# A change to a kernel

A Trainium2 kernel in Tile. Each change is traced through the code before it is run; then its result is given, and at the end why.

## The inputs

From the reference program:

~~~python
D_MODEL = 2048
BATCH = 1
SEQ = 256
DEPTH = 2
ATTN_HEADS = 8
ATTN_HEAD_DIM = 128
REL_BUCKETS = 32
REL_MAX_DISTANCE = 2048
SSD_HEADS = 16
SSD_HEAD_DIM = 64
SSD_INNER = SSD_HEADS * SSD_HEAD_DIM
SSD_GROUPS = 2
SSD_STATE = 128
SSD_CONV = 4
SSD_CHUNK = 256
SSD_CONV_DIM = SSD_INNER + 2 * SSD_GROUPS * SSD_STATE
MOBA_HEADS = ATTN_HEADS
MOBA_WIDTH = MOBA_HEADS * ATTN_HEAD_DIM
MOBA_BLOCK = 256
MOBA_TOPK = 3
MOBA_Q_CHUNK = 32
NSA_Q_HEADS = ATTN_HEADS
NSA_KV_HEADS = 2
NSA_GROUP = NSA_Q_HEADS // NSA_KV_HEADS
NSA_WIDTH = NSA_Q_HEADS * ATTN_HEAD_DIM
NSA_KV_WIDTH = NSA_KV_HEADS * ATTN_HEAD_DIM
NSA_CMP_BLOCK = 32
NSA_CMP_STRIDE = 16
NSA_SEL_BLOCK = 64
NSA_SEL_TOPN = 16
NSA_WINDOW = 512
NSA_Q_CHUNK = 128
RET_HEADS = 8
RET_KEY_DIM = 128
RET_VALUE_DIM = 128
RET_WIDTH = RET_HEADS * RET_VALUE_DIM
RET_CHUNK = 256
ROPE_BASE = 10000.0
FFN_DIM = 5632
FFN_CONV = 3
MIX_WIDTH = SSD_INNER + MOBA_WIDTH
SEQ_MULTIPLE = 256
LN_EPS = 1e-5
NEG = -1e30
~~~

The reference program's inputs, by name, type and shape:

~~~text
x: float32 [1, 256, 2048]
rel_bias: float32 [32, 8]
ev_w_in: float32 [1, 2048, 5648]
ev_conv_w: float32 [1, 4, 1536]
ev_conv_b: float32 [1, 1536]
ev_dt_bias: float32 [1, 16]
ev_a_log: float32 [1, 16]
ev_d_skip: float32 [1, 16]
ev_norm_w: float32 [1, 1024]
ev_w_out: float32 [1, 2048, 2048]
od_w_in: float32 [1, 2048, 6680]
od_cmp_pe: float32 [1, 2, 32, 128]
od_cmp_w1: float32 [1, 2, 4096, 128]
od_cmp_w2: float32 [1, 2, 128, 128]
od_w_out: float32 [1, 2048, 2048]
ffn_w_up: float32 [2, 2048, 11264]
ffn_conv_w: float32 [2, 3, 5632]
ffn_conv_b: float32 [2, 5632]
ffn_w_down: float32 [2, 5632, 2048]
ln_g: float32 [2, 2, 2048]
ln_b: float32 [2, 2, 2048]
~~~

## The kernel

This version passes the check below. Parts that the changes do not touch are left out, as marked.

~~~python
import math
from contextlib import ExitStack
import numpy as np
import concourse.bass as bass
import concourse.tile as tile
from concourse import mybir
F32 = mybir.dt.float32
F32R = mybir.dt.float32r
AF = mybir.ActivationFunctionType
OP = mybir.AluOpType
PSUM = bass.MemoryType.PSUM
DRAM = bass.MemoryType.DRAM
T = 256
DM = 2048
KT = DM // 128
FF = 5632
FT = FF // 128
H = 8
EPS = 1e-5
ALPHA = 4.0 ** 0.25
SCALE = 128.0 ** -0.5
BIG = 1e30
NCMP = 15
AHEAD = 3
EV_Z, EV_XS, EV_B, EV_C, EV_DT, EV_Q, EV_K, EV_V = 0, 1024, 2048, 2304, 2560, 2576, 3600, 4624
OD_Q, OD_KC, OD_VC, OD_KS, OD_VS, OD_KW, OD_VW, OD_G, OD_RQ, OD_RK, OD_RV, OD_RG = (
    0, 1024, 1280, 1536, 1792, 2048, 2304, 2560, 2584, 3608, 4632, 5656)
def cols(*parts):
    return [(a, n) for a, n in parts]
def jobs():
    out = []
    dt, v = EV_DT, EV_V
    out += [("ev_in", "A", cols((dt, 16), (v, 336)), KT), ("ev_in", "A", cols((v + 336, 344)), KT),
            ("ev_in", "A", cols((v + 680, 344)), KT)]
    for c in (EV_B, EV_C, *(EV_XS + 256 * i for i in range(4)), *(EV_Z + 256 * i for i in range(4))):
        out.append(("ev_in", "B", cols((c, 256)), KT))
    for i in range(4):
# ... lines 38 to 44 stand in the diff
    out += [("cmp0", "C", cols((0, 256)), 16), ("od_in", "B", cols((OD_KW, 256)), KT), ("cmp1", "C", cols((0, 256)), 16)]
    out += [("od_in", "B", cols((OD_Q + 256 * i, 256)), KT) for i in range(4)]
    for i in range(4):
        out += [("od_in", "B", cols((OD_RQ + 256 * i, 256)), KT), ("od_in", "B", cols((OD_RK + 256 * i, 256)), KT)]
    out += out_jobs("od_out", KT)
    out += ffn_jobs(1)
    return out
def out_jobs(src, nk):
# ... lines 53 to 64 stand in the diff
        self.tc, self.nc, self.pool, self.slabs, self.done = tc, tc.nc, pool, [], 0
        at = {k: 0 for k in streams}
        self.first = []
        for src, kind, parts, nk in jobs():
            width = sum(n for _, n in parts)
            self.first.append(len(self.slabs))
            for m in slab_sizes(kind, nk):
                self.slabs.append((streams[src], at[src], kind, m, width))
# ... lines 73 to 79 stand in the diff
        n = m * width
        raw = self.pool.tile([128, 1024], F32, name="wraw", bufs=4)
        nc.sync.dma_start(raw[:, :n], bass.AP(tensor=ap.tensor, offset=ap.offset + off, ap=[[n, 128], [1, n]]))
# ... lines 83 to 90 stand in the diff
        self.ready[i] = (hi[:, :n].rearrange("p (k c) -> p k c", k=m), lo[:, :n].rearrange("p (k c) -> p k c", k=m))
    def pump(self, n, pin=False):
        while self.done < min(n, len(self.slabs)):
            self.prep(self.done, pin)
            self.done += 1
    def get(self, i):
        self.pump(max(i + 1, min(i + AHEAD + 1, self.limit)))
        return self.ready.pop(i)
# ... lines 99 to 112 stand in the diff
    with ExitStack() as ctx:
        consts = ctx.enter_context(tc.tile_pool(name="consts", bufs=1))
        keep = ctx.enter_context(tc.tile_pool(name="keep", bufs=1))
        wpool = ctx.enter_context(tc.tile_pool(name="weights", bufs=4))
        acc_pool = ctx.enter_context(tc.tile_pool(name="acc", bufs=2, space=PSUM))
        ps_pool = ctx.enter_context(tc.tile_pool(name="ps", bufs=4, space=PSUM))
        dram = ctx.enter_context(tc.tile_pool(name="scratch", bufs=1, space=DRAM))
        Trunk(tc, nc, I, out, consts, keep, wpool, acc_pool, ps_pool, dram, taps, stop).run()
class Trunk:
    def __init__(self, tc, nc, I, out, consts, keep, wpool, acc_pool, ps_pool, dram, taps, stop):
        self.tc, self.nc, self.I, self.out = tc, nc, I, out
        self.consts, self.keep, self.acc_pool, self.ps_pool, self.dram = consts, keep, acc_pool, ps_pool, dram
# ... lines 125 to 127 left out
        self.fill = Fill()
        self.applies = []
    def ps(self, name="ps"):
        return self.ps_pool.tile([128, 512], F32, name="ps")
    def split(self, hi, lo, src):
        self.nc.scalar.activation(hi, src, AF.Copy)
        self.nc.vector.tensor_tensor(lo, src, hi.bitcast(F32), op=OP.subtract)
    def tap(self, name, ap):
        if name in self.taps:
            self.nc.sync.dma_start(self.taps[name], ap)
    def apply_to(self, k):
        while self.applies and self.applies[0][0] < k:
            self.applies.pop(0)[1]()
    def group_b(self, act, evacs, drain=None):
        nc, w = self.nc, self.w
        first = w.first[self.job]
# ... lines 144 to 155 stand in the diff
            m = w.slabs[s][3]
            if s == (None if drain is None else first + drain):
                self.fill.flush()
            self.apply_to(k0 + m + 2)
            hi, lo = w.get(s)
# ... lines 161 to 200 stand in the diff
        parts = [(dst, acc, tmp)]
        if isinstance(acc, list):
            parts = [(dst[:, i:i + 1, :], a[:, None, :], tmp[:, i:i + 1, :]) for i, a in enumerate(acc)]
        for d, a, t in parts:
            nc.scalar.activation(t, a[:, :, 256:], AF.Copy, scale=sign)
        for d, a, t in parts:
            if sign == 1.0:
                nc.vector.tensor_tensor(d, a[:, :, :256], t, op=OP.add)
            else:
                nc.vector.scalar_tensor_tensor(d, a[:, :, :256], sign, t, op0=OP.mult, op1=OP.add)
    def out_proj(self, act, pool, idx, room):
        nc, r, w = self.nc, self.r, self.w
        sacc, qacc = room
        st = self.ps()
        early = pool.tile([128, 4], F32, name="lne", bufs=1)
        def evac(g):
            def go(acc):
                rg = r[:, 2 * g:2 * g + 2, :]
                nc.vector.tensor_tensor(rg, acc[:, :, :256], rg, op=OP.add)
                nc.vector.tensor_tensor(rg, acc[:, :, 256:], rg, op=OP.add)
                if g == 0:
                    nc.scalar.activation(qacc, rg, AF.Square)
                else:
                    sq = pool.tile([128, 2, 256], F32, name="tmp", bufs=2)
                    nc.scalar.activation(sq, rg, AF.Square)
                    nc.vector.tensor_tensor(sacc, r[:, 0:2, :] if g == 1 else sacc, rg, op=OP.add)
                    nc.vector.tensor_tensor(qacc, qacc, sq, op=OP.add)
            return go
        def evac_one(k):
            def go(acc):
                rk = r[:, k, :]
                nc.vector.tensor_tensor(rk, acc[:, 0, :256], rk, op=OP.add)
                nc.vector.tensor_tensor(rk, acc[:, 0, 256:], rk, op=OP.add)
                sq = pool.tile([128, 2, 256], F32, name="tmp", bufs=2)[:, 0, :]
                nc.scalar.activation(sq, rk, AF.Square)
                if k == 14:
                    nc.vector.tensor_tensor(sacc[:, 0, :], sacc[:, 0, :], rk, op=OP.add)
# ... lines 238 to 245 stand in the diff
                    self.norm(pool, idx, early, late)
            return go
# ... lines 248 to 258 stand in the diff
        for i, p in enumerate(parts):
            for t in range(2):
                self.nc.tensor.matmul(st[:, 2 * i + t:2 * i + t + 1], p[:, t * 128:(t + 1) * 128], self.inv_dm,
                                      start=True, stop=True)
    def norm(self, pool, idx, early, late):
        nc, r, x = self.nc, self.r, self.x
        last = idx == 3
        s = pool.tile([128, 8], F32, name="lnst", bufs=1)
        nc.vector.tensor_tensor(s[:, 0:4], late[:, 0:4], early, op=OP.add)
        bc = [self.ps() for _ in range(2)]
        def spread(i, c):
            for t in range(2):
                nc.tensor.transpose(bc[i][:, t * 128:(t + 1) * 128], s[:, c + t:c + t + 1].to_broadcast([128, 128]),
# ... lines 272 to 274 left out
        nc.vector.tensor_tensor(s[:, 4:6], s[:, 2:4], s[:, 4:6], op=OP.subtract)
        nc.vector.tensor_scalar(s[:, 4:6], s[:, 4:6], 0.0, EPS, op0=OP.max, op1=OP.add)
        nc.gpsimd.tensor_tensor(out=s[:, 6:8], in0=s[:, 4:6], in1=self.mhalf[:, 0:2], op=OP.pow)
        if not last:
            self.w.pump(self.w.limit + 1, pin=True)
        mu = pool.tile([128, 2, 256], F32, name="tmp", bufs=2)[:, 0, :]
        if last:
            nc.scalar.activation(mu, bc[0][:, :256], AF.Copy)
        def centre(k):
            if k < KT:
                if last and k % 3 == 2:
                    nc.gpsimd.tensor_tensor(out=r[:, k, :], in0=r[:, k, :], in1=mu, op=OP.subtract)
# ... lines 287 to 292 left out
        def scale(k):
            if k < KT:
                nc.vector.scalar_tensor_tensor(r[:, k, :], r[:, k, :], g[:, k:k + 1], bc[1][:, :256], op0=OP.mult,
                                               op1=OP.mult)
        def apply(k):
# ... lines 298 to 306 left out
            hi = x[:, k, :256]
# ... lines 308 to 315 left out
    def load_consts(self):
        nc, I, C = self.nc, self.I, self.consts
# ... lines 318 to 351 left out
    def bias_scratch(self):
        nc = self.nc
        self.scr = self.dram.tile([8, 384], F32, name="scr")
        with self.tc.tile_pool(name="bias0", bufs=1) as P:
# ... lines 356 to 362 left out
            nc.vector.scalar_tensor_tensor(vv, ps[:8, :384], -1.0 / SCALE, mk, op0=OP.mult, op1=OP.add)
            nc.sync.dma_start(self.scr, vv)
    def load_bias(self, pool, tmp_pool):
# ... lines 366 to 368 left out
        for a in range(4):
            t = tmp_pool.tile([128, 2, 256], F32, name="tmp", bufs=2)
# ... lines 371 to 373 left out
    def softmax(self, P, S, nb0, nb1, w0, w1, z, stat, j):
        nc = self.nc
        mn = P.tile([128, 2], F32, name="mn", bufs=4)
        for i, (c, n, nb) in enumerate(((0, w0, nb0), (w0, w1, nb1))):
            nc.vector.tensor_tensor_reduce(out=z[:, c:c + n], in0=S[:, c:c + n], in1=nb, scale=SCALE, scalar=3e38,
                                           op0=OP.add, op1=OP.min, accum_out=mn[:, i:i + 1])
# ... lines 380 to 386 stand in the diff
    def attn_steps(self, P, y, ct, h, branches, gate=None, cmp=None):
        nc = self.nc
        st = {}
        nbr = len(branches)
        ncol = 2 * nbr + (2 if cmp else 0)
        def scores():
            stat = P.tile([128, 8], F32, name="stat", bufs=4)
            st["stat"], st["z"] = stat, []
            for b, (q, k, _) in enumerate(branches):
                S = self.ps()
                nc.tensor.matmul(S[:, 0:128], q[:, 0:128], k[:, 0:128], start=True, stop=True)
                nc.tensor.matmul(S[:, 128:384], q[:, 128:256], k, start=True, stop=True)
                if b == 0 and cmp:
                    kc = cmp[0]
                    nc.tensor.matmul(S[:, 384:391], q[:, 0:128], kc[:, 0:7], start=True, stop=True)
                    nc.tensor.matmul(S[:, 391:406], q[:, 128:256], kc, start=True, stop=True)
                z = P.tile([128, 384], F32, name="z", bufs=self.zbufs)
                self.softmax(P, S, self.nb[:, h, 128:256], self.nb[:, h, :], 128, 256, z, stat, 2 * b)
                st["z"].append(z)
                if b == 0 and cmp:
                    zc = P.tile([128, 22], F32, name="zc", bufs=4)
                    self.softmax(P, S[:, 384:406], self.nb[:, h, 159:256:16], self.nb[:, h, 31:256:16], 7, 15, zc,
                                 stat, 2 * nbr)
                    st["zc"] = zc
        def normalise():
            stat = st["stat"]
# ... lines 413 to 459 left out
    def even(self):
        nc, x = self.nc, self.x
        with ExitStack() as ctx:
# ... lines 463 to 466 left out
            xs = P.tile([128, 8, 256], F32, name="xs")
            bc = P.tile([128, 4, 256], F32, name="bc")
            zs = P.tile([128, 8, 256], F32, name="zs")
# ... lines 470 to 475 left out
            self.group_a(x, ev_dtv)
            self.group_a(x, ev_v(336))
            self.group_a(x, ev_v(680))
            def ev_xbc(dst, ct, i):
                def go(acc):
                    pad = pads[i % 2]
                    self.sum_halves(P, pad[:, :, 3:259], acc)
                    for j in range(2):
                        w = self.ecw[:, ct + j, :]
                        nc.scalar.activation(dst[:, j, :], pad[:, j, 3:259], AF.Identity, scale=w[:, 3:4],
                                             bias=self.ecb[:, ct + j:ct + j + 1])
                        for t in range(3):
                            nc.vector.scalar_tensor_tensor(dst[:, j, :], pad[:, j, t:t + 256], w[:, t:t + 1],
                                                           dst[:, j, :], op0=OP.mult, op1=OP.add)
                    nc.scalar.activation(dst, dst, AF.Silu)
                return go
            with self.tc.tile_pool(name="pads", bufs=1) as PP:
# ... lines 493 to 495 left out
                self.group_b(x, [ev_xbc(bc[:, 0:2, :], 8, 0)])
                self.group_b(x, [ev_xbc(bc[:, 2:4, :], 10, 1)])
                for i in range(4):
                    self.group_b(x, [ev_xbc(xs[:, 2 * i:2 * i + 2, :], 2 * i, i)])
            def ev_z(i):
# ... lines 501 to 520 stand in the diff
                    self.group_b(x, [lambda acc: self.sum_halves(P, q, acc, -1.0)])
                    self.group_b(x, [lambda acc: self.sum_halves(P, k, acc)])
                    heads = []
                    for j in range(2):
                        h = 2 * i + j
                        heads.append(self.attn_steps(
                            P2, y, 8 + h, h,
                            [(q[:, j, :], k[:, j, :], lambda t, h=h: V[:, t, h * 128:(h + 1) * 128])]))
                    self.pair(heads)
                self.out_proj(y, P, 0, (bc[:, 0:2], bc[:, 2:4]))
                self.tap("y", y.bitcast(F32))
    def ssd_steps(self, P, y, dt, xs, bc, zs, mask):
# ... lines 533 to 537 left out
        steps = []
        def softplus():
# ... lines 540 to 546 left out
            nc.vector.tensor_scalar(z, e, 2.0, None, op0=OP.add)
# ... lines 548 to 567 left out
        def cb(g):
            def go():
                ps = self.ps()
                B, C = bc[:, g, :], bc[:, 2 + g, :]
                nc.tensor.matmul(ps[:, 0:256], B[:, 0:128], C, start=True, stop=True)
                nc.tensor.matmul(ps[:, 256:384], B[:, 128:256], C[:, 128:256], start=True, stop=True)
                nc.vector.tensor_tensor(cbm[:, g, :], ps[:, 0:384], mask, op=OP.mult)
            return go
        def turn(t, half):
            def go():
                ps = self.ps()
                for j in range(4):
                    nc.tensor.transpose(ps[:, j * 128:(j + 1) * 128], xs[:, 4 * half + j, t * 128:(t + 1) * 128],
                                        self.ident)
                d = dt[:, t, 8 * half:8 * half + 8]
                nc.vector.tensor_tensor(xdt[:, t, half * 512:(half + 1) * 512].rearrange("p (h e) -> p h e", h=8),
                                        ps.rearrange("p (h e) -> p h e", h=8),
                                        d[:, :, None].to_broadcast([128, 8, 64]), op=OP.mult)
            return go
        st = {}
        def decay(h):
            def go():
                rb = self.ps()
                for t in range(2):
                    nc.tensor.transpose(rb[:, t * 128:(t + 1) * 128], acum[:, t, h:h + 1].to_broadcast([128, 128]),
                                        self.ident)
                L = P.tile([128, 384], F32, name="L", bufs=2)
                nc.vector.tensor_scalar(L[:, 0:256], rb[:, 0:256], acum[:, 0, h:h + 1], 0.0, op0=OP.subtract,
                                        op1=OP.min)
                nc.vector.tensor_scalar(L[:, 256:384], rb[:, 128:256], acum[:, 1, h:h + 1], 0.0, op0=OP.subtract,
                                        op1=OP.min)
                nc.scalar.activation(L, L, AF.Exp)
                nc.vector.tensor_tensor(L, L, cbm[:, h // 8, :], op=OP.mult)
                st[h] = L
            return go
        def diag(ct):
            def go():
                ps = self.ps()
                for j in range(2):
                    h = 2 * ct + j
                    L, o = st.pop(h), ps[64 * j:64 * j + 64, :]
                    xh = [xdt[:, t, 64 * h:64 * h + 64] for t in range(2)]
                    nc.tensor.matmul(o[:, 0:128], xh[0], L[:, 0:128], start=True, stop=True)
                    nc.tensor.matmul(o[:, 128:256], xh[0], L[:, 128:256], start=True, stop=False)
                    nc.tensor.matmul(o[:, 128:256], xh[1], L[:, 256:384], start=False, stop=True)
                nc.vector.scalar_tensor_tensor(xs[:, ct, :], xs[:, ct, :], self.dsk[:, ct:ct + 1], ps[:, :256],
                                               op0=OP.mult, op1=OP.add)
                nc.vector.tensor_tensor(zs[:, ct, :], zs[:, ct, :], xs[:, ct, :], op=OP.mult)
                nc.scalar.activation(xs[:, ct, :], zs[:, ct, :], AF.Square)
                if ct % 4:
                    a = xs[:, ct - ct % 4, :]
                    nc.gpsimd.tensor_tensor(out=a, in0=a, in1=xs[:, ct, :], op=OP.add)
            return go
        def rms(g):
            def go():
                ps = self.ps()
                for t in range(2):
# ... lines 625 to 631 stand in the diff
        def scale(g):
            def go():
                s = st["rms", g]
                b = self.ps()
                for t in range(2):
                    nc.tensor.transpose(b[:, t * 128:(t + 1) * 128], s[:, 2 + t:3 + t].to_broadcast([128, 128]),
                                        self.ident)
                for ct in range(4 * g, 4 * g + 4):
                    nc.vector.scalar_tensor_tensor(zs[:, ct, :], zs[:, ct, :], self.nw[:, ct:ct + 1], b[:, :256],
                                                   op0=OP.mult, op1=OP.mult)
                    self.split(y[:, ct, :256], y[:, ct, 256:], zs[:, ct, :])
            return go
        steps += [softplus, cb(0), cb(1), cumulate]
        steps += [turn(t, g) for g in range(2) for t in range(2)]
        for ct in range(8):
            steps += [decay(2 * ct), decay(2 * ct + 1)]
# ... lines 648 to 657 stand in the diff
        with ExitStack() as ctx:
            P = ctx.enter_context(self.tc.tile_pool(name="odd", bufs=1))
            self.zbufs = 4
            y = P.tile([128, KT, 512], F32R, name="y")
            with self.tc.tile_pool(name="odd2", bufs=1) as P2:
                rv = P2.tile([128, 2, 1024], F32, name="rv")
                rg = P2.tile([128, 2, 1024], F32, name="rg")
                vs = P2.tile([128, 2, 256], F32, name="vs")
                vw = P2.tile([128, 2, 256], F32, name="vw")
                gt = P2.tile([128, 2, 24], F32, name="gt")
                gates = P2.tile([128, H, 6], F32, name="gates")
                kv = {n: P2.tile([128, 2, 256], F32, name=n) for n in ("ks", "kw")}
                kcmp = P2.tile([128, 30], F32, name="kcmp")
                vcmp = P2.tile([15, 2, 128], F32, name="vcmp")
                row = P2.tile([128, 1], F32, name="row")
# ... lines 673 to 680 stand in the diff
                def ev_vsg(acc):
                    nc.scalar.activation(gt, acc[:, :, 256:280], AF.Tanh, scale=0.5)
                    nc.vector.tensor_copy(vs, acc[:, :, :256])
                    nc.vector.tensor_scalar(gt, gt, 0.5, 0.5, op0=OP.mult, op1=OP.add)
                    g = gt.rearrange("p t (h b) -> p h b t", b=3)
                    nc.vector.tensor_copy(gates[:, :, 0:2], g[:, :, 1, :])
# ... lines 687 to 689 left out
                self.group_a(x, ev_vsg)
                self.group_a(x, put(vw))
                self.fill.flush()
                dec = P2.tile([128, H, 256], F32, name="dec")
                xbs = []
                def ev_cmp(i):
                    def go(acc):
                        src = P2.tile([128, 2, 256], F32, name="q", bufs=2)
                        self.sum_halves(P2, src, acc)
                        parts = [(slice(0, 32), src.rearrange("p e (b j) -> p j e b", j=16)),
                                 (slice(32, 34), self.pe[:, i, :].rearrange("p (a j) -> p j a", j=16))]
                        hi, lo = (y[:, 8 + 4 * i + 2 * n:10 + 4 * i + 2 * n, :].rearrange(
                            "p k c -> p (k c)")[:, :544].rearrange("p (j c) -> p j c", c=34) for n in range(2))
                        for c, v in parts:
                            h, l = hi[:, :, c], lo[:, :, c]
                            if c.start == 0:
                                h, l = (t.rearrange("p j (e b) -> p j e b", e=2) for t in (h, l))
                            self.split(h, l, v)
                        xbs.append((hi, lo))
# ... lines 709 to 718 left out
                for i in range(4):
                    q = P2.tile([128, 2, 256], F32, name="q", bufs=2)
                    self.group_b(x, [lambda acc: self.sum_halves(P2, q, acc, -1.0)])
                    heads = []
                    for j in range(2):
# ... lines 724 to 726 left out
                        heads.append(self.attn_steps(
                            P2, y, h, h,
# ... lines 729 to 731 left out
                    self.pair(heads)
                def ev_rot(dst):
                    def go(acc):
                        self.sum_halves(P2, dst, acc)
                        sw = P2.tile([128, 2, 256], F32, name="tmp", bufs=2)
                        nc.vector.stream_shuffle(sw, dst, [i ^ 1 for i in range(32)])
                        c, s = (cs[:, i, :][:, None, :].to_broadcast([128, 2, 256]) for i in range(2))
                        nc.vector.tensor_tensor(dst, dst, c, op=OP.mult)
                        nc.vector.tensor_tensor(sw, sw, s, op=OP.mult)
                        nc.vector.tensor_tensor(dst, dst, sw, op=OP.add)
                    return go
                for i in range(4):
                    q = P2.tile([128, 2, 256], F32, name="q", bufs=2)
                    k = P2.tile([128, 2, 256], F32, name="k", bufs=2)
# ... lines 746 to 752 stand in the diff
                self.tap("y1", y.bitcast(F32))
    def compress(self, P, i, xh, xl, kcmp, vcmp):
        nc, w = self.nc, self.w
        first = w.first[self.job]
        self.job += 1
        acc = self.acc_pool.tile([128, 2, 512], F32, name="acc")[:34, 0, :256]
        for s in range(4):
            wh, wl = w.get(first + s)
            for kk in range(4):
                j = 4 * s + kk
                nc.tensor.matmul(acc, xh[:, j, :], wh[:, kk, :], start=(j == 0), stop=False)
                nc.tensor.matmul(acc, xh[:, j, :], wl[:, kk, :], start=False, stop=False)
                nc.tensor.matmul(acc, xl[:, j, :], wh[:, kk, :], start=False, stop=(j == 15))
# ... lines 766 to 768 left out
            self.fill.pop()
        st = {}
        def turn():
# ... lines 772 to 777 left out
            nc.vector.tensor_tensor(c, h[:, 32:33], h[:, 67:68], op=OP.add)
            st["u"] = self.gelu(P, h, c)
        def project():
            u, o = st["u"], self.ps()
            if i == 0:
                nc.tensor.matmul(o[:, :30], self.w2[:, 0, :], u, start=True, stop=True)
                nc.vector.tensor_copy(kcmp, o[:, :30])
            else:
                for e in range(2):
# ... lines 787 to 793 stand in the diff
        u = P.tile([128, 30], F32, name="cu", bufs=1)
        a, b = (h[:, 34 * n:34 * n + 32].rearrange("p (e m) -> p e m", e=2)[:, :, n:n + NCMP] for n in range(2))
        nc.vector.scalar_tensor_tensor(v.rearrange("p (e m) -> p e m", e=2), a, c, b, op0=OP.add, op1=OP.add)
        nc.vector.tensor_tensor(u, v, v, op=OP.mult)
        nc.vector.tensor_scalar(u, u, 0.044715, 1.0, op0=OP.mult, op1=OP.add)
        nc.vector.tensor_tensor(u, u, v, op=OP.mult)
        nc.scalar.activation(u, u, AF.Tanh, scale=math.sqrt(2.0 / math.pi))
        nc.vector.tensor_scalar(u, u, 1.0, 0.5, op0=OP.add, op1=OP.mult)
        nc.vector.tensor_tensor(u, u, v, op=OP.mult)
        return u
    def ret_steps(self, P, y, h, q, k, rv, rg, dec):
        nc = self.nc
        st = {}
        sl = slice(h * 128, (h + 1) * 128)
        def inner():
            S = self.ps()
            nc.tensor.matmul(S[:, 0:256], k[:, 0:128], q, start=True, stop=True)
            nc.tensor.matmul(S[:, 256:384], k[:, 128:256], q[:, 128:256], start=True, stop=True)
            m = P.tile([128, 384], F32, name="z", bufs=self.zbufs)
            nc.vector.tensor_tensor(m[:, 0:256], S[:, 0:256], dec[:, h, :], op=OP.mult)
            nc.vector.tensor_tensor(m[:, 256:384], S[:, 256:384], dec[:, h, 0:128], op=OP.mult)
            st["m"] = m
        def values():
            m = st["m"]
            o = self.ps()
            nc.tensor.matmul(o[:, 0:128], m[:, 0:128], rv[:, 0, sl], start=True, stop=True)
            nc.tensor.matmul(o[:, 128:256], m[:, 128:256], rv[:, 0, sl], start=True, stop=False)
# ... lines 821 to 828 left out
            nc.vector.tensor_scalar(rs, a[:, :, 1], EPS, None, op0=OP.add)
            nc.gpsimd.tensor_tensor(out=rs, in0=rs, in1=self.mhalf[:, 0:2], op=OP.pow)
            t1 = P.tile([128, 2, 128], F32, name="gny", bufs=2)
            for t in range(2):
                nc.vector.scalar_tensor_tensor(t1[:, t, :], o[:, t * 128:(t + 1) * 128], a[:, t, 0:1], rg[:, t, sl],
                                               op0=OP.subtract, op1=OP.mult)
            for t in range(2):
                nc.scalar.activation(t1[:, t, :], t1[:, t, :], AF.Copy, scale=rs[:, t:t + 1])
            st["t1"] = t1
        def turn():
            t1 = st["t1"]
# ... lines 840 to 843 left out
        return inner, values, turn
    def ffn(self, layer):
        nc, x = self.nc, self.x
        with ExitStack() as ctx:
            P = ctx.enter_context(self.tc.tile_pool(name="ffn", bufs=1))
            g = P.tile([128, FT, 512], F32R, name="g")
# ... lines 850 to 858 stand in the diff
                        ct = 2 * j + i
                        w = self.fcw[:, layer, ct, :]
                        nc.scalar.activation(c[:, i, :], pad[:, i, 2:258], AF.Identity, scale=w[:, 2:3],
                                             bias=self.fcb[:, layer, ct:ct + 1])
                        for t in range(2):
# ... lines 864 to 879 stand in the diff
        nc = self.nc
        self.r = self.keep.tile([128, KT, 256], F32, name="r")
        self.x = self.keep.tile([128, KT, 512], F32R, name="x")
        for c in range(8):
# ... lines 884 to 891 stand in the diff
            self.fill.add(lambda p=p: nc.vector.tensor_scalar(p, p, ALPHA, None, op0=OP.mult))
        self.bias_scratch()
        self.even()
        if self.stop == "even":
            return
# ... lines 897 to 903 left out
def _pack(w, mine):
    parts = []
    for kind, spec, nk in mine:
# ... lines 907 to 909 left out
        for m in slab_sizes(kind, nk):
            parts.append(sub[128 * k:128 * (k + m)].reshape(m, 128, sub.shape[1]).transpose(1, 0, 2).reshape(-1))
# ... lines 912 to 916 left out
def host_arrays(inp):
# ... lines 918 to 924 left out
    A = {}
    for name, w in src.items():
        A[name] = _pack(w, [(k, c, n) for s, k, c, n in jobs() if s == name])
# ... lines 928 to 954 left out
    A["c_late"] = np.tile(np.where(d < 0, BIG, 0.0).astype(f), (8, 1))
# ... lines 956 to 965 left out
def kernel(**inputs):
    import concourse.bacc as _bacc
    from concourse.bass_utils import run_bass_kernel_spmd as _run
    A = host_arrays(inputs)
    nc = _bacc.Bacc("TRN2", target_bir_lowering=False, num_devices=1)
    I = {k: nc.dram_tensor(f"in_{k}", v.shape, mybir.dt.from_np(v.dtype), kind="ExternalInput").ap()
# ... lines 972 to 977 left out
~~~

## The check

Each version is built for the chip and then run in the instruction-level simulator with its race detector on. The run must end, and the outputs must be finite and agree with the reference within bounds. A version can fail by a data race, a semaphore race, a deadlock, NaN or inf, wrong values, a read of memory that it has not written, or a refusal by the build. The simulator fills memory that was never written with NaN and refuses most reads of bytes that still belong to an earlier tile. Tile gives a tile its slot at its first write; tiles of one tag take their slots in the order in which the code first writes them, while other ready work may be reordered; a deadlock over slots is found when the kernel is built. The race detector takes semaphore waits and drains, with what follows from them, as order. Queue order serves between TensorE's matmuls and transposes, except in the row-tile case below; on another engine it does not order a compute instruction's write after an earlier compute instruction's read, whatever the distance. It also counts as data races, when nothing orders them, two engines on one PSUM bank and 32-partition quadrant, reads included; two matmuls from different row tiles of one tiling mode into one bank and quadrant; and two Pool instructions in which different Q7 cores both read or both write the same 16 partitions, the cores being counted from each operand's start partition. A wait on an engine's compute instruction covers its earlier compute instructions. Most reads of SBUF or PSUM bytes last written under another tensor's name are refused, padding included.

## Change 1, to the kernel above

~~~diff
--- before.py
+++ after.py
@@ -38,7 +38,7 @@
         out += [("ev_in", "B", cols((EV_Q + 256 * i, 256)), KT), ("ev_in", "B", cols((EV_K + 256 * i, 256)), KT)]
     out += out_jobs("ev_out", KT)
     out += ffn_jobs(0)
-    out += [("od_in", "A", cols((OD_RV + 512 * i, 512)), KT) for i in range(2)]
+    out += [("od_in", "D", cols((OD_RV, 1024)), KT)]
     out += [("od_in", "A", cols((OD_RG + 512 * i, 512)), KT) for i in range(2)]
     out += [("od_in", "A", cols((OD_VS, 256), (OD_G, 24)), KT), ("od_in", "A", cols((OD_VW, 256)), KT)]
     out += [("od_in", "B", cols((c, 256)), KT) for c in (OD_KC, OD_VC, OD_KS)]
@@ -53,12 +53,12 @@
     return [(src, "B", cols((256 * i, 256)), nk) for i in range(7)] + [
         (src, "S", cols((1792 + 128 * i, 128)), nk) for i in range(2)]
 def ffn_jobs(layer):
-    out = [(f"up{layer}", "D", cols((0, 256), (FF, 256)), KT)]
-    for j in range(1, FT // 2):
-        out += [(f"up{layer}", "B", cols((256 * j, 256)), KT), (f"up{layer}", "B", cols((FF + 256 * j, 256)), KT)]
+    starts = [c + 256 * j for j in range(FT // 2) for c in (0, FF)]
+    out = [(f"up{layer}", "D", cols(*((c, 256) for c in starts[:3])), KT)]
+    out += [(f"up{layer}", "B", cols((c, 256)), KT) for c in starts[3:]]
     return out + out_jobs(f"down{layer}", FT)
 def slab_sizes(kind, nk):
-    m = {"A": 2, "D": 2, "B": 4, "S": 8, "C": 4}[kind]
+    m = {"A": 2, "D": 1, "B": 4, "S": 8, "C": 4}[kind]
     return [min(m, nk - k) for k in range(0, nk, m)]
 class Weights:
     def __init__(self, tc, pool, streams):
@@ -73,7 +73,6 @@
                 at[src] += 128 * m * width
         self.ready = {}
         self.limit = len(self.slabs)
-        self.on_pool = set()
     def prep(self, i, pin=False):
         nc = self.nc
         ap, off, kind, m, width = self.slabs[i]
@@ -83,8 +82,7 @@
         hi = self.pool.tile([128, 1024], F32R, name="whi", bufs=4)
         lo = self.pool.tile([128, 1024], F32R, name="wlo", bufs=4)
         a = nc.scalar.activation(hi[:, :n], raw[:, :n], AF.Copy)
-        eng = nc.gpsimd if i in self.on_pool else nc.vector
-        b = eng.tensor_tensor(lo[:, :n], raw[:, :n], hi[:, :n].bitcast(F32), op=OP.subtract)
+        b = nc.vector.tensor_tensor(lo[:, :n], raw[:, :n], hi[:, :n].bitcast(F32), op=OP.subtract)
         if pin:
             self.tc.keep_in_program_order(a)
             self.tc.keep_in_program_order(b)
@@ -99,14 +97,17 @@
 class Fill:
     def __init__(self):
         self.q = []
+        self.rate, self.due = 1.0, 0.0
     def add(self, *steps):
         self.q += steps
-    def pop(self, n=1):
-        for _ in range(n):
-            if self.q:
-                self.q.pop(0)()
+    def pop(self):
+        self.due = min(self.due + self.rate, 1.99)
+        if self.q and self.due >= 1.0:
+            self.due -= 1.0
+            self.q.pop(0)()
     def flush(self):
-        self.pop(len(self.q))
+        while self.q:
+            self.q.pop(0)()
 def build(tc, I, out, taps=None, stop=None):
     nc = tc.nc
     taps = taps or {}
@@ -144,12 +145,12 @@
         self.job += 1
         nk = act.shape[1]
         width = w.slabs[first][4]
-        acc = self.acc_pool.tile([128, 2, 512], F32, name="acc")
-        accs, outs = [acc], [acc[:, o, :] for o in range(min(width // 128, 2))]
-        if len(evacs) == 2:
-            accs.append([self.ps(), self.ps()])
-            outs += accs[1]
-        every = 2 if len(outs) <= 2 else 1
+        accs = [self.acc_pool.tile([128, 2, 512], F32, name="acc") for _ in evacs[:2]]
+        units = [[a[:, o, :] for o in range(min(width // 128, 2))] for a in accs]
+        if len(evacs) == 3:
+            units.append([self.ps(), self.ps()])
+            accs.append(units[2])
+        every = 2 if len(evacs) == 1 else 1
         s = first
         k0 = 0
         while k0 < nk:
@@ -161,40 +162,45 @@
             s += 1
             for kk in range(m):
                 k = k0 + kk
-                for o, acc in enumerate(outs):
-                    wh, wl = hi[:, kk, o * 128:(o + 1) * 128], lo[:, kk, o * 128:(o + 1) * 128]
-                    if k < nk - 1:
-                        nc.tensor.matmul(acc, wh, act[:, k, :], start=(k == 0), stop=False)
-                        nc.tensor.matmul(acc[:, :256], wl, act[:, k, :256], start=False, stop=False)
-                    else:
-                        nc.tensor.matmul(acc[:, :256], wl, act[:, k, :256], start=False, stop=False)
-                        nc.tensor.matmul(acc, wh, act[:, k, :], start=False, stop=True)
-                if k == nk - 1:
-                    for evac, a in zip(evacs, accs):
-                        evac(a)
+                c = 0
+                for unit, evac, whole in zip(units, evacs, accs):
+                    for acc in unit:
+                        wh, wl = hi[:, kk, c:c + 128], lo[:, kk, c:c + 128]
+                        c += 128
+                        if k < nk - 1:
+                            nc.tensor.matmul(acc, wh, act[:, k, :], start=(k == 0), stop=False)
+                            nc.tensor.matmul(acc[:, :256], wl, act[:, k, :256], start=False, stop=False)
+                        else:
+                            nc.tensor.matmul(acc[:, :256], wl, act[:, k, :256], start=False, stop=False)
+                            nc.tensor.matmul(acc, wh, act[:, k, :], start=False, stop=True)
+                    if k == nk - 1:
+                        evac(whole)
                 if kk % every == every - 1:
                     self.fill.pop()
             k0 += m
-    def group_a(self, act, evac):
+    def group_a(self, act, *evacs):
         nc, w = self.nc, self.w
         first = w.first[self.job]
         self.job += 1
         _, _, _, m, width = w.slabs[first]
-        acc = self.acc_pool.tile([128, 2, 512], F32, name="acc")
+        width //= len(evacs)
+        accs = [self.acc_pool.tile([128, 2, 512], F32, name="acc") for _ in evacs]
         for s in range(KT // m):
             self.apply_to(m * s + m + 2)
             hi, lo = w.get(first + s)
             for kk in range(m):
                 k = m * s + kk
-                for t in range(2):
-                    xh, xl = act[:, k, t * 128:(t + 1) * 128], act[:, k, 256 + t * 128:256 + (t + 1) * 128]
-                    o = acc[:, t, :width]
-                    nc.tensor.matmul(o, xh, hi[:, kk, :], start=(k == 0), stop=False)
-                    nc.tensor.matmul(o, xh, lo[:, kk, :], start=False, stop=False)
-                    nc.tensor.matmul(o, xl, hi[:, kk, :], start=False, stop=(k == KT - 1))
-                if k == KT - 1:
-                    evac(acc)
-                self.fill.pop()
+                for i, (acc, evac) in enumerate(zip(accs, evacs)):
+                    wh, wl = (a[:, kk, i * width:(i + 1) * width] for a in (hi, lo))
+                    for t in range(2):
+                        xh, xl = act[:, k, t * 128:(t + 1) * 128], act[:, k, 256 + t * 128:256 + (t + 1) * 128]
+                        o = acc[:, t, :width]
+                        nc.tensor.matmul(o, xh, wh, start=(k == 0), stop=False)
+                        nc.tensor.matmul(o, xh, wl, start=False, stop=False)
+                        nc.tensor.matmul(o, xl, wh, start=False, stop=(k == KT - 1))
+                    if k == KT - 1:
+                        evac(acc)
+                    self.fill.pop()
     def sum_halves(self, pool, dst, acc, sign=1.0):
         nc = self.nc
         tmp = pool.tile([128, 2, 256], F32, name="tmp", bufs=2)
@@ -238,8 +244,10 @@
                     nc.vector.tensor_tensor(qacc[:, 0, :], qacc[:, 0, :], sq, op=OP.add)
                     for a in (sacc, qacc):
                         nc.gpsimd.tensor_tensor(out=a[:, 0, :], in0=a[:, 0, :], in1=a[:, 1, :], op=OP.add)
-                    self.token_sums(st, [sacc[:, 0], qacc[:, 0]])
-                    nc.vector.tensor_copy(early, st[:, 0:4])
+                    def sums():
+                        self.token_sums(st, [sacc[:, 0], qacc[:, 0]])
+                        nc.vector.tensor_copy(early, st[:, 0:4])
+                    self.fill.add(*[lambda: None] * 3, sums)
                 else:
                     late = self.ps()
                     self.token_sums(late, [rk, sq])
@@ -248,11 +256,11 @@
         for g in range(7):
             self.group_b(act, [evac(g)], 3 if g == 0 else None)
         self.fill.flush()
+        self.fill.rate = 1.0
         self.group_b(act, [evac_one(14)])
         if idx < 3:
             nxt = w.first[self.job + 1]
             w.limit = nxt + 3
-            w.on_pool |= set(range(nxt + 3, nxt + 8))
         self.group_b(act, [evac_one(15)])
         w.limit = len(w.slabs)
     def token_sums(self, st, parts):
@@ -380,7 +388,7 @@
         for i, (c, n) in enumerate(((0, w0), (w0, w1))):
             nc.scalar.activation(z[:, c:c + n], z[:, c:c + n], AF.Exp, scale=-1.0, bias=mn[:, i:i + 1],
                                  accum_out=stat[:, j + i:j + i + 1])
-    def pair(self, heads, wait=1):
+    def pair(self, heads, wait=2):
         self.fill.add(*[lambda: None] * wait)
         (a0, a1, a2), (b0, b1, b2) = heads
         self.fill.add(a0, b0, a1, b1, a2, b2)
@@ -501,20 +509,20 @@
                 def go(acc):
                     dst = zs[:, 2 * i:2 * i + 2, :]
                     self.sum_halves(P, dst, acc)
-                    nc.scalar.activation(dst, dst, AF.Silu)
+                    th = P.tile([128, 2, 256], F32, name="tmp", bufs=2)
+                    nc.scalar.activation(th, dst, AF.Tanh, scale=0.5)
+                    nc.vector.scalar_tensor_tensor(dst, th, 1.0, dst, op0=OP.add, op1=OP.mult)
                 return go
             self.zbufs = 3
             with self.tc.tile_pool(name="even2", bufs=1) as P2:
                 mask = P2.tile([128, 384], F32, name="mask")
                 nc.sync.dma_start(mask, self.I["c_mask"])
                 self.load_bias(P2, P)
+                self.fill.flush()
+                self.fill.add(*self.ssd_steps(P2, y, dt, xs, bc, zs, mask))
+                self.fill.rate = 0.72
                 for i in range(4):
                     self.group_b(x, [ev_z(i)])
-                self.fill.flush()
-                self.tap("xs", xs)
-                self.tap("zs", zs)
-                self.tap("bcs", bc)
-                self.fill.add(*self.ssd_steps(P2, y, dt, xs, bc, zs, mask))
                 for i in range(4):
                     q = P2.tile([128, 2, 256], F32, name="q", bufs=2)
                     k = P2.tile([128, 2, 256], F32, name="k", bufs=2)
@@ -625,7 +633,7 @@
                     nc.tensor.matmul(ps[:, t:t + 1], xs[:, 4 * g, t * 128:(t + 1) * 128], self.ones[:, 0:1],
                                      start=True, stop=True)
                 s = P.tile([128, 4], F32, name="rms", bufs=2)
-                nc.vector.tensor_scalar(s[:, 0:2], ps[:, 0:2], 1.0 / 512, EPS, op0=OP.mult, op1=OP.add)
+                nc.vector.tensor_scalar(s[:, 0:2], ps[:, 0:2], 1.0 / 512, 4.0 * EPS, op0=OP.mult, op1=OP.add)
                 nc.gpsimd.tensor_tensor(out=s[:, 2:4], in0=s[:, 0:2], in1=self.mhalf[:, 0:2], op=OP.pow)
                 st["rms", g] = s
             return go
@@ -648,10 +656,10 @@
             if ct:
                 steps.append(diag(ct - 1))
             if ct == 4:
-                steps.append(rms(0))
+                steps += [lambda: None, rms(0)]
             if ct == 5:
                 steps.append(scale(0))
-        steps += [diag(7), rms(1), scale(1)]
+        steps += [diag(7), lambda: None, lambda: None, rms(1), lambda: None, scale(1)]
         return steps
     def odd(self):
         nc, x = self.nc, self.x
@@ -673,8 +681,7 @@
                 nc.sync.dma_start(row, self.I["c_row"])
                 def put(dst):
                     return lambda acc: nc.scalar.activation(dst, acc[:, :, :dst.shape[2]], AF.Copy)
-                for i in range(2):
-                    self.group_a(x, put(rv[:, :, 512 * i:512 * i + 512]))
+                self.group_a(x, *(put(rv[:, :, 512 * i:512 * i + 512]) for i in range(2)))
                 for i in range(2):
                     dst = rg[:, :, 512 * i:512 * i + 512]
                     self.group_a(x, lambda acc: nc.scalar.activation(dst, acc, AF.Silu))
@@ -746,7 +753,7 @@
                     self.group_b(x, [ev_rot(q)])
                     self.group_b(x, [ev_rot(k)])
                     heads = [self.ret_steps(P2, y, 2 * i + j, q[:, j, :], k[:, j, :], rv, rg, dec) for j in range(2)]
-                    self.pair(heads, 3)
+                    self.pair(heads, 5)
                 self.out_proj(y, P2, 2, (kv["ks"], kv["kw"]))
                 self.tap("kcmp", kcmp)
                 self.tap("vcmp", vcmp)
@@ -787,7 +794,7 @@
                     nc.tensor.matmul(o[:15, e * 128:(e + 1) * 128], u[:, 15 * e:15 * e + 15], self.w2[:, 1, :],
                                      start=True, stop=True)
                 nc.vector.tensor_copy(vcmp.rearrange("p a b -> p (a b)"), o[:15, :256])
-        self.fill.add(turn, lambda: None, project)
+        self.fill.add(*[lambda: None] * 2, turn, *[lambda: None] * 2, project)
     def gelu(self, P, h, c):
         nc = self.nc
         v = P.tile([128, 30], F32, name="cv", bufs=1)
@@ -850,9 +857,10 @@
             pads = [P.tile([128, 2, 258], F32, name=f"fpad{i}") for i in range(2)]
             for p in pads:
                 nc.vector.memset(p[:, :, 0:2], 0.0)
-            for j in range(FT // 2):
-                c = P.tile([128, 2, 256], F32, name="c", bufs=2)
-                def ev_a(acc):
+            held = {}
+            def ev_a(j):
+                def go(acc):
+                    held[j] = c = P.tile([128, 2, 256], F32, name="c", bufs=2)
                     pad = pads[j % 2]
                     self.sum_halves(P, pad[:, :, 2:258], acc)
                     for i in range(2):
@@ -864,16 +872,18 @@
                             nc.vector.scalar_tensor_tensor(c[:, i, :], pad[:, i, t:t + 256], w[:, t:t + 1], c[:, i, :],
                                                            op0=OP.mult, op1=OP.add)
                     nc.scalar.activation(c, c, AF.Silu)
-                def ev_u(acc):
+                return go
+            def ev_u(j):
+                def go(acc):
                     u = P.tile([128, 2, 256], F32, name="u", bufs=1)
                     self.sum_halves(P, u, acc)
-                    nc.vector.tensor_tensor(u, u, c, op=OP.mult)
+                    nc.vector.tensor_tensor(u, u, held.pop(j), op=OP.mult)
                     self.split(g[:, 2 * j:2 * j + 2, :256], g[:, 2 * j:2 * j + 2, 256:], u)
-                if j == 0:
-                    self.group_b(x, [ev_a, ev_u])
-                else:
-                    self.group_b(x, [ev_a])
-                    self.group_b(x, [ev_u])
+                return go
+            evacs = [f(j) for j in range(FT // 2) for f in (ev_a, ev_u)]
+            self.group_b(x, evacs[:3])
+            for e in evacs[3:]:
+                self.group_b(x, [e])
             self.fill.flush()
             self.out_proj(g, P, 2 * layer + 1, (pads[0][:, :, 2:258], pads[1][:, :, 2:258]))
     def run(self):
@@ -884,8 +894,7 @@
             p = slice(2 * c, 2 * c + 2)
             nc.sync.dma_start(self.r[:, p, :], self.I["x"][:, 512 * c:512 * c + 512].rearrange("p (k t) -> p k t", k=2))
             self.split(self.x[:, p, :256], self.x[:, p, 256:], self.r[:, p, :])
-            if c < AHEAD:
-                self.w.pump(c + 1)
+            self.w.pump(c + 1)
         self.load_consts()
         for c in range(4):
             p = self.r[:, 4 * c:4 * c + 4, :]
~~~

### Trace

1. Hunks in order.
- Jobs: the two A jobs for RV become one D job, width 1024. The `ffn_jobs` D job takes three parts, width 768. D slabs get m=1.
- `on_pool` goes; every `lo` is written on Vector.
- `Fill` gains `rate` and `due`.
- `group_b` takes up to three evacs: two `acc` tiles plus two `ps` tiles. `group_a` takes several evacs.
- `out_proj`: `sums` moves to the fill queue and the rate is reset.
- `pair` waits 2; the retention pairs wait 5.
- `ev_z` uses Tanh; the SSD steps are queued before the z groups at rate 0.72; rms uses `4.0 * EPS`; no-op steps are added.
- `odd` makes one `group_a` call for rv. `compress` gets more no-ops.
- `ffn` gets factories and `held`.
- `run` pumps 8 slabs instead of 3.

2. Jobs against slabs. D elements per partition: 1·1024 for RV and 1·768 for up, both within `[128, 1024]`. `starts` is 0, FF, 256, FF+256, ..., 44 entries. The first three match `evacs[:3]` = a0, u0, a1; the other 41 match u1, a2, u2, ... in the same alternation. One `self.job += 1` is spent per job in each place. `_pack` takes its sizes from the same `slab_sizes`, so streams and reads agree.

3. `apply_to` with m=1. `group_a` calls `apply_to(s + 3)` and then uses k=s; with m=2 it was 2s+4 for a largest k of 2s+1. The margin is 3 in both. `group_b` has `k0 + m + 2`, also 3 past the largest k. The producers of x stay as far ahead as before.

4. PSUM in wide groups. An `acc` tile is 2·512·4 = 4096 bytes, two banks; two slots are four banks, and `ps` has the other four. In `group_a`, `o = acc[:, t, :512]` fills one bank per t, so each `start` clears only its own bank. In `group_b`, c runs 0, 128, ..., 640 over six outputs, each in its own bank. Could the two `ps` tiles starve? At the start of ffn, `bc[0]` and `bc[1]` are still needed by the applies, while `st` and `late` have been read into `early` and `s`. Two slots serve the two outputs, and the queue is empty there. The second `acc` slot is freed by an evacuation already issued. `whole` for the third unit is a list, which `isinstance(acc, list)` handles.

5. ffn last k. At k=15 the order is unit 0, ev_a(0), unit 1, ev_u(0) with `held.pop(0)`, unit 2, ev_a(1). Tag `c` has two slots, c0 is read before c1 is written, and u1 comes next. j is bound by the factories. Each write of `pads[j % 2]` follows its earlier readers in the text, and Tile tracks those accesses.

6. The first pump. Question: slabs 0..7 are prepared before any `get`, with four slots in `whi` and `wlo`; is that a cycle? The write of slab 4's `hi` needs slab 0's matmuls. Those need slab 0 and x chunk 0, and nothing from slabs 4..7. `pin` is False, so these instructions are not held in program order, and the x splits, ready sooner, can go first. `raw` slot 0 returns once slab 0's `lo` is written. The tag order 0, 1, ..., 7 is also the order of consumption. Later, `get(5)` pumps slab 8, which takes slab 4's slot, already consumed in the text. `ssd_steps` has the same shape: four `L` tiles are written before `diag(0)` with `bufs=2`. No cycle.

7. Pinned pump. `limit = nxt + 3`, then `pump(limit + 1, pin=True)` prepares nxt+3, whose slot belongs to slab nxt-1. The last matmuls of that slab precede the evac that calls `norm`. The pinned Vector subtract waits only on earlier work.

8. SSD before z. With `due` capped at 1.99, the pops after c calls are about floor(1.27 + 0.72c). Step numbers: diag(0)=13, diag(2)=19, diag(4)=27, diag(6)=34, scale(1)=40. Each z group makes 8 calls, and its evac precedes the last one.
- diag(0) runs at call 17; zs 0,1 were written before call 8.
- diag(2) runs at call 25; zs 2,3 before call 16.
- diag(4) runs at call 36; zs 4,5 before call 24.
- diag(6) runs at call 46; zs 6,7 before call 32.
Thus no `zs` read precedes its write in the text. `turn` (steps 5 to 8) still reads xs before any diag overwrites it.

9. y before `out_proj`. There are 12 groups, 96 calls. The 40 SSD steps end near call 54. Pair 0 (8 steps) enters at 48 and pair 1 at 64; both are done by about 78. Pair 2 enters at 80, and 16 calls give 11 steps, enough for its 8. Pair 3 enters at 96 and writes y 14 and 15. `out_proj` group 0 flushes at slab 3, before the matmuls of k=12..15, so its reads of 14 and 15 follow their writes. The same flush precedes the evac that writes `qacc` into bc.

10. odd. At rate 1 every call pops. The compress steps (6) fit the 8 calls of the group between cmp0 and cmp1, and the first q group. Attention pairs of 8 steps fit one q group; the last step falls after the next q is written, and `q` has two slots. Retention pairs have 11 steps in 16 calls; the last pair again ends by the flush, provided y 14,15 are its outputs. The lines that write them are not printed.

11. `sums`. It is added in the evac of k=14 behind three no-ops. One pop follows in that group, and at least 8 calls come in the last one, so `early` is written before `norm` adds it. `sacc` and `qacc` are not touched by evac 15, which uses rk and sq. `st` takes its `ps` slot at the later write, before `late`.

12. Silu as Tanh. (tanh(z/2)+1)·z is 2·silu(z). The gated product doubles and its mean square is 4 times larger; with 4·EPS the inverse root halves, so y is the same. `th` is a second `tmp` tile, written after the first has been read.

13. Engine rules. The moved `lo` has both inputs in SBUF on Vector, starting at partition 0. The new Vector op reads only SBUF. The evacs read PSUM from Scalar and Vector only. Pool work shrinks, so no new Pool pair appears.

14. Weighing. No certain fault was met. The riskiest new access is `out_proj` reading y while the slower queue still holds steps; `if s == (None if drain is None else first + drain)` with its flush closes it. The eight-slab pump comes second and rests on unpinned work going out as it becomes ready. The forecast is a pass.

Verdict before the run: it passes the check (chance of passing: 82 in 100).

### Result

The version passed the check.

## Why change 1 passed

A near version read memory that it had not written, or went out of bounds:

~~~text
RuntimeError: Attempt to read data for sbuf tensor y_177 (id: 42) accessed memory that's uninitialized
~~~

From that version to this one:

~~~diff
--- before.py
+++ after.py
@@ -102,5 +102,5 @@
         self.q += steps
     def pop(self):
-        self.due = min(self.due + self.rate, 1.0)
+        self.due = min(self.due + self.rate, 1.99)
         if self.q and self.due >= 1.0:
             self.due -= 1.0
~~~

The place where it could most easily have broken is `out_proj` in `even`, which reads `y` while a queue at `self.fill.rate = 0.72` may still hold the steps that write it. The flush at `drain` 3 covers only k = 12..15. Earlier k need the queue to keep pace, and `self.due = min(self.due + self.rate, 1.99)` does that by carrying the remainder over.

Twelve groups of 8 calls give 96. With 1.99 the 40 SSD steps end near call 54, pairs 0 and 1 (8 steps each) by about 78, and pair 2, added at 80, before 96. Only pair 3 (k = 14, 15) is left for the flush.

With a cap of 1.0, 1.44 is cut to 1.0 and each pop leaves 0, so only every second call pops. That gives 48 steps in 96 calls: 40 SSD plus pair 0. Before k = 10 at most three more steps run, the two no-ops of pair 1 and its `a0`, so heads 2 and 3 have not written `y` 10 and 11. The message, a read of uninitialized `y_177`, fits this; it does not name the slice or function, so `even` and k = 10 are likely. At rate 1.0 either cap pops on every call. The rule, a refusal to read memory never written, comes from the check and the message; the counts come from the code.

On a chip. No chip run of this version is shown, and a pass in the simulator leaves that open.

The trace in hindsight. The forecast was right. Step 9 decided it, with the rate from step 8.

Step 9: "16 calls give 11 steps" is false. The queue is empty before call 80, so `due` stands at 1.99 and 16 calls allow 12; pair 2 needs 8.

Step 14: the flush "closes it" is false for k below 12. The near version keeps that flush and still fails; the 1.99 cap makes the earlier writes come in time.

Step 10's retention outputs rested on left-out lines. The pass settles, for the simulator, the doubts over the eight-slab pump and the last retention pair.

To carry over. When work that writes a buffer is paced by a fractional credit, count the pops under the cap as well as the rate, and check each reading k against them, since a later flush protects only the reads after it.
